# A change to a kernel

A Trainium2 kernel in raw Bass. Each change is traced through the code before it is run; then its result is given, and at the end why.

## The inputs

From the reference program:

~~~python
D_MODEL = 1024
BATCH = 1
SEQ = 256
DEPTH = 2
GRID_W = 64
CTX_LEN = 256
EPS = 1e-6
CONV_DIM = 512
CONV_WIDTH = 31
MLSTM_HEADS = 4
MLSTM_QK = 64
MLSTM_V = 128
MLSTM_CHUNK = 64
AB_SIZES = (CONV_DIM, CONV_DIM, MLSTM_HEADS * MLSTM_QK, MLSTM_HEADS * MLSTM_QK,
            MLSTM_HEADS * MLSTM_V, MLSTM_HEADS * MLSTM_V, 4 * MLSTM_HEADS)
AB_IN = sum(AB_SIZES)
AB_OUT = CONV_DIM + MLSTM_HEADS * MLSTM_V
MLA_HEADS = 16
MLA_Q_LORA = 512
MLA_KV_LORA = 256
MLA_NOPE = 64
MLA_ROPE = 32
MLA_V = 64
MLA_QK = MLA_NOPE + MLA_ROPE
MLA_IN = MLA_Q_LORA + MLA_KV_LORA + MLA_ROPE
ROPE_BASE = 10000.0
ATTN_BLOCK = 128
FFN_DIM = 2816
FFN_CONV_WIDTH = 3
HEAD_DIM = 64
ROPE_THETA = 10000.0
SWA_HEADS = 16
SWA_KV_HEADS = 4
SWA_WINDOW = 128
SWA_BLOCK = 128
SWA_Q = SWA_HEADS * HEAD_DIM
SWA_KV = SWA_KV_HEADS * HEAD_DIM
SWA_IN = SWA_Q + 2 * SWA_KV
NSA_HEADS = 16
NSA_KV_HEADS = 4
CMP_LEN = 32
CMP_STRIDE = 16
CMP_HIDDEN = 256
SEL_BLOCK = 64
SEL_TOPN = 16
NSA_WINDOW = 512
def setup_inputs(seed=0):
    out = dict(first_inputs(seed))
    for name, value in second_inputs(seed + 1).items():
        if name != "x":
            out[name + "_2"] = value
    return out
def setup_inputs(seed=0):
    import zlib
    import numpy as np
    out = dict(_drawn_inputs(seed))
    spreads = {}
    factors = {'ab_conv_b': 6.993,
     'ab_ln_b': 8.0,
     'ab_head_gain': 3.324,
     'mla_q_norm': 7.595,
     'mla_kv_norm': 4.507,
     'mla_q_gain': 8.0,
     'mla_k_gain': 8.0,
     'ffn_conv_b': 6.928,
     'a_sinks_2': 22.32,
     'b_cmp_pos_k_2': 8.0,
     'b_cmp_pos_v_2': 3.825,
     'b_cmp_k_w1_2': 4.328,
     'b_cmp_k_w2_2': 3.83}
    for name, (base, spread) in spreads.items():
        noise = np.random.default_rng([zlib.crc32(name.encode()), seed]).standard_normal(out[name].shape)
        drawn = base * np.exp(spread * noise) if base else spread * noise
        out[name] = jnp.asarray(drawn.astype(out[name].dtype))
    for name, factor in factors.items():
        out[name] = (out[name] * factor).astype(out[name].dtype)
    return out
~~~

## The kernel

This version passes the check below. Parts that the changes do not touch are left out, as marked.

~~~python
import math
import numpy as np
import concourse.bass as bass
from concourse import mybir
from concourse.alu_op_type import AluOpType as ALU
F32 = mybir.dt.float32
F32R = mybir.dt.float32r
BF16 = mybir.dt.bfloat16
U32 = mybir.dt.uint32
ACT = mybir.ActivationFunctionType
AX = mybir.AxisListType
P = 128
D = 1024
KD = D // P
T = 256
# ... lines 16 to 30 left out
ADA_CHUNKS = 6 * D // 512
EXTRA = (2 * T - 1) // (P + 1)
# ... lines 33 to 39 left out
UNIT = KD * P
# ... lines 41 to 43 left out
DQ = D // DUNIT
# ... lines 45 to 54 left out
BASE = {}
# ... lines 56 to 78 left out
def program(nc, stream, table, x_in, out, upto=None):
# ... lines 80 to 96 left out
    ps = nc.alloc_psum_tensor("ps", [P, 8, 512], F32)
# ... lines 98 to 111 left out
    masks_ready, slot_read, out_stored = sem("masks_ready"), sem("slot_read"), sem("out_stored")
# ... lines 113 to 143 left out
    def slots_read(eng, stage, n):
        eng.wait_ge(slot_read, BASE[stage] + n)
# ... lines 146 to 148 left out
    parts = nc.alloc_sbuf_tensor("parts", [P, PARTS], F32R)
    class Cut:
        def __init__(self, name, stage, W, nu):
# ... lines 152 to 154 left out
            self.x_lead = parts[:, 0:at].rearrange("p (k t) -> p k t", k=KD)
            self.x_rest = parts[:, at:2 * at].rearrange("p (k t) -> p k t", k=KD)
            w = parts[:, 2 * at:2 * at + 2 * nb * UNIT].rearrange("p (a b k c) -> p a b k c", a=2, b=nb, k=KD)
            self.w_lead, self.w_rest = w[:, 0], w[:, 1]
            self.G = Signals("cut", name + "_cut", x_lead=KD, x_rest=KD, lead=nu, rest=nu // 2, product=nu)
        def lead(self, act, g):
            if g >= self.nu:
                return
            n = BASE[self.stage] + g // UPS
            act.eng.wait_ge(weights_ready[n % NS], 16 * (n // NS + 1))
            if g >= self.buffers:
                self.G.wait(act.eng, "product", g - self.buffers + 1)
            nc.scalar.activation(self.w_lead[:, g % self.buffers], units(ring[:, n % NS, :])[:, g % UPS], ACT.Copy)\
              .then_inc(self.G["lead"], 1)
        def rest(self, dve, g):
            if g >= self.nu:
                return
            n = BASE[self.stage] + g // UPS
            self.G.wait(dve.eng, "lead", g + 1)
            nc.vector.tensor_tensor(self.w_rest[:, g % self.buffers], units(ring[:, n % NS, :])[:, g % UPS],
                                    self.w_lead[:, g % self.buffers].bitcast(F32), ALU.subtract)\
              .then_inc(slot_read if g % UPS == UPS - 1 else self.G["rest"], 1)
        def input_lead(self, act, k, src):
            nc.scalar.activation(self.x_lead[:, k, :], src, ACT.Copy).then_inc(self.G["x_lead"], 1)
        def input_rest(self, dve, k, src):
            self.G.wait(dve.eng, "x_lead", k + 1)
            nc.vector.tensor_tensor(self.x_rest[:, k, :], src, self.x_lead[:, k, :].bitcast(F32), ALU.subtract)\
              .then_inc(self.G["x_rest"], 1)
        def unit(self, pe, g, dst, t0=0):
            if g % UPS == UPS - 1:
                slots_read(pe.eng, self.stage, g // UPS + 1)
            else:
                assert pe.slots.n == BASE[self.stage] + g // UPS
                pe.slots.n += 1
                self.G.wait(pe.eng, "rest", g // UPS + 1)
            wl, wr = self.w_lead[:, g % self.buffers], self.w_rest[:, g % self.buffers]
            for k in range(KD):
                if g == 0:
                    self.G.wait(pe.eng, "x_rest", k + 1)
                xl, xr = self.x_lead[:, k, t0:], self.x_rest[:, k, t0:]
# ... lines 195 to 220 left out
    def ada_products(pe, layer, first, count):
        if first == 0:
# ... lines 223 to 225 left out
        for s in range(first, first + count):
# ... lines 227 to 234 left out
            mm.then_inc(slot_read, 1)
    def ada_turns(pe, layer, first, count):
        for chunk in range(first, first + count):
# ... lines 238 to 246 left out
    def ada_rows_out(eng, copy, layer, first, count):
        for chunk in range(first, first + count):
# ... lines 249 to 311 left out
    def mixer0():
# ... lines 313 to 338 left out
        def tensor(pe):
# ... lines 340 to 348 left out
            mm.then_inc(slot_read, 1)
            for s, banks in enumerate([(5, 6), (0, 1)]):
# ... lines 351 to 357 left out
                mm.then_inc(slot_read, 1)
            eng.wait_ge(sem("conv_in_ready"), 4)
            eng.wait_ge(sem("m_qk_ready"), 2)
            for s in range(2):
# ... lines 362 to 366 left out
                mm.then_inc(slot_read, 1)
# ... lines 368 to 370 left out
            for s, banks in enumerate([(0, 1), (4, 2)]):
# ... lines 372 to 376 left out
                mm.then_inc(slot_read, 1)
# ... lines 378 to 427 left out
        def scalar(act):
            eng = act.eng
            C.lead(act, 0)
# ... lines 431 to 433 left out
            C.lead(act, 1)
            for b in range(4):
                for c in range(2):
                    C.lead(act, 2 * b + C.buffers + c)
# ... lines 438 to 448 left out
            for n, bank in enumerate((5, 6, 0, 1)):
                slots_read(eng, "ab", 6 + n // 2)
                nc.scalar.activation(qk[:, n, :], ps[:, bank, :], ACT.Copy,
                                     scale=(1.0 if n < 2 else QK_M ** -0.5)).then_inc(sem("m_qk_ready"), 1)
            slots_read(eng, "ab", 9)
            for t, bank in enumerate((2, 3, 5, 6)):
                nc.scalar.activation(v1[:, t, :, 0:V_M], ps[:, bank, :].rearrange("p (h v) -> p h v", h=HEADS_M),
                                     ACT.Copy).then_inc(sem("m_v_ready"), 1)
# ... lines 457 to 460 left out
            nc.scalar.activation(gcol[:, :, :], ps[:, 3, :].rearrange("p (t r) -> p t r", t=4), ACT.Copy)\
# ... lines 462 to 466 left out
            for i in range(2 * HEADS_M):
# ... lines 468 to 480 left out
                ada_rows_out(eng, lambda o, v: nc.scalar.activation(o, v, ACT.Copy), 1,
# ... lines 482 to 500 left out
        def vector(dve):
            eng = dve.eng
            eng.wait_ge(sem("m_borders_ready"), 1)
            C.rest(dve, 0)
            for k in range(KD):
                C.input_rest(dve, k, h[:, k, :])
            C.rest(dve, 1)
            for b in range(4):
                for c in range(2):
                    C.rest(dve, 2 * b + C.buffers + c)
# ... lines 511 to 518 left out
            dve.add(nc.vector.tensor_tensor(mx, mx, lfs, ALU.subtract))
# ... lines 520 to 532 left out
            for r in (f, g):
                dve.add(nc.vector.tensor_tensor(rows[r, :], gi[r, :], cum[r, :], ALU.subtract))
# ... lines 535 to 543 left out
            nc.vector.scalar_tensor_tensor(rows[32:36, :], cum[f, :], -1.0, mx[f, :], ALU.mult, ALU.subtract)
            nc.vector.scalar_tensor_tensor(rows[96:100, :], cum[g, :], -1.0, mx[g, :], ALU.mult, ALU.subtract)\
# ... lines 546 to 608 left out
            for b in range(4):
                nc.vector.tensor_tensor(u[:, b, :], u[:, b, :], ps[:, 7, :], ALU.subtract)\
# ... lines 611 to 628 left out
    def out_proj(name, plan, c0, ready, layer=None, gate=None, src=None):
# ... lines 630 to 636 left out
        def scalar(act):
            for g in range(2):
                C.lead(act, g)
# ... lines 640 to 642 left out
            for g in range(2, KD):
                C.lead(act, g)
        def vector(dve):
            for g in range(2):
                C.rest(dve, g)
            for k in range(KD):
                C.input_rest(dve, k, src[:, k, c0:NTOK])
            for g in range(2, C.buffers):
                C.rest(dve, g)
            for m in range(KD):
                C.rest(dve, m + C.buffers)
# ... lines 654 to 667 left out
    def ffn(name, nblk, c0, conv, layer, gate, src_ready, src):
# ... lines 669 to 679 left out
        def tensor(pe):
# ... lines 681 to 687 left out
            for q in range(DQ):
                if q >= 2:
                    R.wait(pe.eng, "x", 2 * (q - 1))
                for f in range(nblk):
# ... lines 692 to 697 left out
                    if n % DPS == DPS - 1:
                        mm.then_inc(slot_read, 1)
        def scalar(act):
            C.lead(act, 0)
# ... lines 702 to 704 left out
            for g in range(1, C.buffers):
                C.lead(act, g)
            for f in range(nblk):
                for c in range(2):
                    C.lead(act, 2 * f + C.buffers + c)
# ... lines 710 to 719 left out
        def vector(dve):
            C.rest(dve, 0)
            for k in range(KD):
                C.input_rest(dve, k, src[:, k, c0:NTOK])
            for g in range(1, C.buffers):
                C.rest(dve, g)
            for f in range(nblk):
                for c in range(2):
                    C.rest(dve, 2 * f + C.buffers + c)
# ... lines 729 to 749 left out
    def attention(name, n_it, scores, segments, factors, values, exp_scale, before):
# ... lines 751 to 787 left out
        def scalar(act):
            for step in range(n_it + 2):
# ... lines 790 to 805 left out
                if step >= 2:
                    it = step - 2
                    head, i = it // TT, it % TT
                    if head % 2 == 1 and i == TT - 1:
                        G.wait(act.eng, "out", it + 1)
                        nc.scalar.activation(h[:, head // 2, T:NTOK], ps[:, 6 + (head // 2) % 2, 0:T], ACT.Copy)\
# ... lines 812 to 870 left out
    def mla_proj():
# ... lines 872 to 892 left out
        S = lambda s: sem(f"mla_{s}")
        def tensor(pe):
            eng = pe.eng
            for s in range(2):
# ... lines 897 to 903 left out
                mm.then_inc(slot_read, 1)
# ... lines 905 to 909 left out
            mm.then_inc(slot_read, 1)
# ... lines 911 to 927 left out
            for n in range(3):
# ... lines 929 to 933 left out
                mm.then_inc(slot_read, 1)
            w0 = pe.slots.take().rearrange("p (n k c) -> p n k c", n=2, k=2)
            w1 = pe.slots.take().rearrange("p (n k c) -> p n k c", n=2, k=2)
            for n in range(len(tiles)):
                if n + 1 < len(tiles) and tiles[n + 1][0] == "k":
# ... lines 939 to 944 left out
                    for c in range(4):
# ... lines 946 to 951 left out
                        else:
                            mm.then_inc(slot_read, 1)
# ... lines 954 to 961 left out
        def scalar(act):
# ... lines 963 to 969 left out
            nc.scalar.activation(kr[:, :, :], ps[:, 6, 0:4 * ROPE].rearrange("p (t c) -> p t c", t=4), ACT.Copy)\
# ... lines 971 to 975 left out
            for n in range(3):
                slots_read(eng, "mla_uq", n + 1)
                for t in range(2):
                    nc.scalar.activation(q_raw[:, t, n * 512:(n + 1) * 512], ps[:, 2 * n + t, :], ACT.Copy)\
                      .then_inc(S("q_raw"), 1)
            def fill(n):
# ... lines 982 to 985 left out
                if kind == "q":
                    eng.wait_ge(S("q_raw"), 6)
                    nc.scalar.activation(tile.rearrange("p h c -> p (h c)"), q_raw[:, t, :], ACT.Copy)\
                      .then_inc(S("tile"), 1)
                else:
                    for c in range(4):
                        ukv_chunk_done(eng, t, c)
                        nc.scalar.activation(tile[:, 4 * c:4 * c + 4, 0:NOPE],
                                             ps[:, c, :].rearrange("p (h c) -> p h c", h=4)[:, :, 0:NOPE], ACT.Copy)\
                          .then_inc(S("k_taken"), 1)
                    nc.scalar.activation(tile[:, :, NOPE:QK_MLA], kr[:, t:t + 1, :].to_broadcast([P, H_MLA, ROPE]),
                                         ACT.Copy).then_inc(S("tile"), 1)
# ... lines 998 to 1021 left out
        def turned_out(eng, unit, n, c):
# ... lines 1023 to 1026 left out
            if unit is nc.scalar:
                if 4 * n + c:
                    eng.wait_ge(S("turned"), 4 * n + c)
                nc.scalar.activation(dst, src, ACT.Copy).then_inc(S("turned"), 1)
# ... lines 1031 to 1033 left out
        def vector(dve):
# ... lines 1035 to 1051 left out
            for n, (kind, t) in enumerate(tiles):
# ... lines 1053 to 1074 left out
                else:
# ... lines 1076 to 1085 left out
                    nc.vector.tensor_tensor(r1, tm[:, 0], tm[:, 1], ALU.subtract)
# ... lines 1087 to 1102 left out
    def layer_norm(name, after, which):
# ... lines 1104 to 1116 left out
        def vector(dve):
            after(dve.eng, KD)
            G.wait(dve.eng, "mean", 1)
            for k in range(KD):
                nc.vector.tensor_tensor(cen[:, k, :], x[:, k, T:NTOK], ps[:, 0, 0:T], ALU.subtract)\
# ... lines 1122 to 1141 left out
    def swa():
# ... lines 1143 to 1150 left out
        S = lambda s: sem(f"swa_{s}")
# ... lines 1152 to 1155 left out
        def tensor(pe):
# ... lines 1157 to 1166 left out
            mm.then_inc(slot_read, 1)
            rotate_tensor(pe, name, jobs, lambda n: pe.eng.wait_ge(S("copied"), 10), (4, 5, 6, 7))
        def scalar(act):
            C.lead(act, 0)
# ... lines 1171 to 1173 left out
            for g in range(1, C.buffers):
                C.lead(act, g)
            for b in range(10):
                C.lead(act, b + C.buffers)
                C.done(act.eng, b + 1)
                dst = q[:, b, :] if b < 8 else k[:, b - 8, :]
                nc.scalar.activation(dst, ps[:, b % 8, 0:T], ACT.Copy).then_inc(S("copied"), 1)
            slots_read(act.eng, "swa_in", 6)
            for t in range(TT):
                nc.scalar.activation(v[:, t, :], ps[:, 2 + t, 0:T], ACT.Copy).then_inc(S("v"), 1)
        def vector(dve):
            C.rest(dve, 0)
            for k in range(KD):
                C.input_rest(dve, k, x[:, k, T:NTOK])
            for g in range(1, 10):
                C.rest(dve, g)
# ... lines 1190 to 1240 left out
    def nsa():
# ... lines 1242 to 1258 left out
        S = lambda s: sem(f"nsa_{s}")
# ... lines 1260 to 1273 left out
        def tensor(pe):
# ... lines 1275 to 1280 left out
            for s in range(2):
# ... lines 1282 to 1286 left out
                mm.then_inc(slot_read, 1)
# ... lines 1288 to 1295 left out
            for n in range(2):
# ... lines 1297 to 1299 left out
                for m in range(2):
# ... lines 1301 to 1304 left out
                    mm.then_inc(slot_read, 1)
# ... lines 1306 to 1319 left out
        def scalar(act):
            eng = act.eng
            C.lead(act, 0)
# ... lines 1323 to 1325 left out
            for g in range(1, C.buffers):
                C.lead(act, g)
            for b in range(16):
                C.lead(act, b + C.buffers)
                C.done(eng, b + 1)
                dst = q[:, b, :] if b < 8 else kvs[:, (b - 8) // 2, b % 2, :]
                nc.scalar.activation(dst, ps[:, b % 8, 0:T], ACT.Copy).then_inc(S("copied"), 1)
            slots_read(eng, "nsa_in", 10)
            for t in range(TT):
                nc.scalar.activation(v[:, t, :, :], ps[:, t, :].rearrange("p (n c) -> p n c", n=2), ACT.Copy)\
# ... lines 1336 to 1344 left out
            nc.scalar.activation(kcc, ps[:, 3, 0:NB], ACT.Copy).then_inc(S("kcc"), 1)
            eng.wait_ge(S("vcc_done"), 1)
            nc.scalar.activation(vcc[0:NCMP, :, :], ps[0:NCMP, 2, 0:KV2 * HD].rearrange("p (g c) -> p g c", g=KV2),
                                 ACT.Copy).then_inc(S("vcc"), 1)
        def vector(dve):
            eng = dve.eng
            C.rest(dve, 0)
            for k in range(KD):
                C.input_rest(dve, k, x[:, k, T:NTOK])
            for g in range(1, 16):
                C.rest(dve, g)
# ... lines 1356 to 1399 left out
        att = attention("nsa", H2 * TT, scores, segments, factors, values, HD ** -0.5,
                        before)
        return dict(name=name, tensor=tensor, scalar=scalar, vector=vector), att
    def moe():
        NR = NEXP + EXTRA
        NU, ND = F2, F2 * D // SLOT
        NSL = NU + ND
        GRP = 4
        NG = NU // GRP
        FAR = 1e6
        x_tok, hid, t1, hT, S_, Sg, GT, y, lg, mx8, ix8, pick, gate, RK, GV, sel, part, sm = carve(
            TT * D, F2 * P, 2 * GRP * P, 2 * GRP * P, TT * P, TT * P, T, D, TT * NEXP, TT * NEXP, TT * NEXP,
            2 * TT * NEXP, TT * NEXP, TT * (NR + 1), TT * (NR + 1), EXTRA * NEXP, EXTRA * NEXP, 96)
        x_tok = x_tok.rearrange("p (t k c) -> p t k c", t=TT, k=KD)
        CUTS, NC = 4, 2 * NU
        x_lead = parts[:, 0:UNIT].rearrange("p (k s) -> p k s", k=KD)
        x_rest = parts[:, UNIT:2 * UNIT].rearrange("p (k s) -> p k s", k=KD)
        w_cut = parts[:, 2 * UNIT:(2 + 2 * CUTS) * UNIT].rearrange("p (a b k c) -> p a b k c", a=2, b=CUTS, k=2)
        hid = hid.rearrange("p (f s) -> p f s", f=F2)
        t1 = t1.rearrange("p (b c) -> p b c", b=2)
        hT = hT.rearrange("p (b c) -> p b c", b=2)
        S_ = S_.rearrange("p (t s) -> p t s", t=TT)
        Sg = Sg.rearrange("p (t s) -> p t s", t=TT)
        lg = lg.rearrange("p (t e) -> p t e", t=TT)
        mx8 = mx8.rearrange("p (t e) -> p t e", t=TT)
        ix8u = ix8.bitcast(U32).rearrange("p (t e) -> p t e", t=TT)
        pick = pick.rearrange("p (n t e) -> p n t e", n=2, t=TT)
        gate = gate.rearrange("p (t e) -> p t e", t=TT)
        RK = RK.rearrange("p (t r) -> p t r", t=TT)
        GV = GV.rearrange("p (t r) -> p t r", t=TT)
        sel = sel.rearrange("p (j e) -> p j e", j=EXTRA)
        part = part.rearrange("p (j e) -> p j e", j=EXTRA)
        rounds_u = nc.alloc_sbuf_tensor("rounds", [P, 1 + EXTRA], U32)
        first = BASE["moe"]
        S = lambda s: sem(f"moe_{s}")
        iota8 = col("iota")[:, 0:NEXP]
        def round_count(eng):
            eng.wait_ge(S("rounds"), 1)
            return eng.value_load(rounds_u[0:1, 0:1], min_val=NEXP, max_val=NR)
        def extra_slots(sync):
            sp = sync.eng
            n = round_count(sp)
            with sp.If(n > NEXP):
                with sp.Fori(NEXP, n) as r:
                    e = sp.value_load(rounds_u[0:1, bass.ds(r - (NEXP - 1), 1)], min_val=0, max_val=NEXP - 1)
                    for i in range(NSL):
                        s = (first + i) % NS
                        sp.wait_ge(slot_read, r * NSL + (first + i + 1 - NS))
                        sp.dma_start(ring[:, s, :],
                                     stream[bass.ds(e * NSL + (first + i), 1), :, :].rearrange("o p c -> (o p) c"))\
                          .then_inc(weights_ready[s], 16)
        def gather(eng):
            for k in range(KD):
                for t in range(TT):
                    mm = nc.tensor.matmul(ps[:, 2 + k // 4, (k % 4) * P:(k % 4 + 1) * P], x_tok[:, t, k, :],
                                          S_[:, t, :], start=(t == 0), stop=(t == TT - 1))
            mm.then_inc(S("gathered"), 1)
        def tensor(pe):
            eng = pe.eng
            rw = col("router").rearrange("p (k e) -> p k e", k=KD)
            for k in range(KD):
                signals["ln3"].wait(eng, "x", k + 1)
            for t in range(TT):
                for k in range(KD):
                    mm = nc.tensor.matmul(ps[:, 7, t * NEXP:(t + 1) * NEXP], x[:, k, T + t * P:T + (t + 1) * P],
                                          rw[:, k, :], start=(k == 0), stop=(k == KD - 1))
            mm.then_inc(S("logits"), 1)
            for t in range(TT):
                for k in range(KD):
                    mm = nc.tensor.transpose(ps[:, 2 + 2 * t + k // 4, (k % 4) * P:(k % 4 + 1) * P],
                                             x[:, k, T + t * P:T + (t + 1) * P], ident)
                mm.then_inc(S("x_turn"), 1)
            eng.wait_ge(S("picked"), 1)
            R = ps[:, 7, 64:64 + 3 * NEXP].rearrange("p (n e) -> p n e", n=3)
            for c, ops in enumerate([[("before", 0)], [("before", 1), ("over1024", 0)],
                                     [("over1024", 0), ("over1024", 1)]]):
                ops = [(m, n, t) for m, t in ops for n in range(2)]
                for j, (m, n, t) in enumerate(ops):
                    mm = nc.tensor.matmul(R[:, c, :], col(m), pick[:, n, t, :], start=(j == 0), stop=(j == len(ops) - 1))
            mm.then_inc(S("ranked"), 1)
# ... lines 1480 to 1486 stand in the diff
                    return ring[:, (first + i) % NS, :]
                def hidden_turn(g):
                    eng.wait_ge(S("hidden"), r * NG + (g + 1))
# ... lines 1490 to 1496 stand in the diff
                eng.wait_ge(S("x_rest"), r * 2 + 2)
                for g in range(NG):
                    if g >= 2:
                        eng.wait_ge(S("hidden"), r * NG + (g - 1))
                    for i in range(8 * g, 8 * g + 8):
                        if i % 2:
                            eng.wait_ge(slot_read, r * NSL + (first + i // 2 + 1))
                        else:
                            eng.wait_ge(S("rest"), r * NU + (i // 2 + 1))
                        dst = ps[:, 2 * (g % 2) + i // 4 % 2, :]
                        for m in range(2):
                            k = 2 * (i % 4) + m
                            wl, wr = w_cut[:, 0, i % CUTS, m, :], w_cut[:, 1, i % CUTS, m, :]
                            nc.tensor.matmul(dst, x_lead[:, k, :], wl, start=(k == 0), stop=False)
# ... lines 1511 to 1526 stand in the diff
                        w = slot(NU + f // 2).rearrange("p (f c) -> p f c", f=2)
                    for c in range(2):
                        mm = nc.tensor.matmul(ps[:, 4 + c, :], hid[:, f, :], w[:, f % 2, c * 512:(c + 1) * 512],
# ... lines 1530 to 1546 stand in the diff
            nc.scalar.activation(lg[:, :, :], ps[:, 7, 0:TT * NEXP].rearrange("p (t e) -> p t e", t=TT), ACT.Copy)\
              .then_inc(S("lg"), 1)
            for t in range(TT):
                eng.wait_ge(S("x_turn"), t + 1)
                nc.scalar.activation(x_tok[:, t, :, :], ps[:, 2 + 2 * t:4 + 2 * t, :].rearrange("p a (k c) -> p (a k) c", c=P),
# ... lines 1552 to 1557 stand in the diff
                    if i >= NC:
                        return
                    q = first + i // 2
                    eng.wait_ge(weights_ready[q % NS], r * (16 * NSL // NS) + 16 * (q // NS + 1))
                    if i >= CUTS:
                        eng.wait_ge(S("product"), r * NC + (i - CUTS + 1))
                    nc.scalar.activation(w_cut[:, 0, i % CUTS], ring[:, q % NS, (i % 2) * UNIT:(i % 2 + 1) * UNIT]
                                         .rearrange("p (k c) -> p k c", k=2), ACT.Copy).then_inc(S("lead"), 1)
                def hidden_out(g):
                    eng.wait_ge(S("turn"), r * NG + (g + 1))
# ... lines 1568 to 1581 stand in the diff
                    eng.wait_ge(S("product"), r * NC + 8 * (g + 1))
                    if g >= 2:
                        eng.wait_ge(S("hidden"), r * NG + (g - 1))
                    nc.scalar.activation(t1[:, g % 2, :], ps[:, 2 * (g % 2), :], ACT.Silu).then_inc(S("silu"), 1)
                    if g >= 1:
                        hidden_out(g - 1)
                    if g == 3:
# ... lines 1589 to 1596 stand in the diff
            ins.then_inc(signal, 1)
        def vector(dve):
            eng = dve.eng
            eng.wait_ge(S("lg"), 1)
            for t in range(TT):
                dve.add(nc.vector.max(mx8[:, t, :], lg[:, t, :]))
            dve.settle()
            for t in range(TT):
                dve.add(nc.vector.max_index(ix8u[:, t, :], mx8[:, t, :], lg[:, t, :]))
            dve.settle()
            nc.vector.tensor_tensor(sm[:, 0:2], mx8[:, :, 1], mx8[:, :, 0], ALU.subtract).then_inc(S("diff"), 1)
            dve.add(nc.vector.tensor_copy(sm[:, 4:8].rearrange("p (t n) -> p t n", t=TT), ix8u[:, :, 0:2]))
            dve.settle()
            for t in range(TT):
                for m in range(2):
                    ins = nc.vector.tensor_scalar(pick[:, m, t, :], iota8, sm[:, 4 + 2 * t + m:5 + 2 * t + m], None,
                                                  ALU.is_equal)
            ins.then_inc(S("picked"), 1)
            eng.wait_ge(S("picked"), 1)
            eng.wait_ge(S("exp"), 1)
            dve.add(nc.vector.tensor_scalar(sm[:, 8:10], sm[:, 2:4], 1.0, None, ALU.add))
            dve.settle()
            dve.add(nc.vector.reciprocal(sm[:, 10:12], sm[:, 8:10]))
            dve.settle()
            dve.add(nc.vector.tensor_tensor(sm[:, 12:14], sm[:, 10:12], sm[:, 2:4], ALU.mult))
            dve.settle()
            for t in range(TT):
                dve.add(nc.vector.tensor_scalar(gate[:, t, :], pick[:, 0, t, :], sm[:, 10 + t:11 + t], None, ALU.mult))
            dve.settle()
            for t in range(TT):
                dve.add(nc.vector.scalar_tensor_tensor(GV[:, t, 0:NEXP], pick[:, 1, t, :], sm[:, 12 + t:13 + t],
                                                       gate[:, t, :], ALU.mult, ALU.add))
            dve.settle()
            dve.add(nc.vector.tensor_tensor(gate[:, :, :], pick[:, 0, :, :], pick[:, 1, :, :], ALU.add))
            dve.settle()
            dve.add(nc.vector.tensor_scalar(gate[:, :, :], gate[:, :, :], -FAR, FAR, ALU.mult, ALU.add))
            dve.add(nc.vector.memset(RK[:, :, NR:NR + 1], FAR))
            dve.add(nc.vector.memset(GV[:, :, NR:NR + 1], 0.0))
            dve.settle()
            eng.wait_ge(S("ranked"), 1)
            R = ps[:, 7, 64:64 + 3 * NEXP].rearrange("p (n e) -> p n e", n=3)
            dve.add(nc.vector.scalar_tensor_tensor(RK[:, :, 0:NEXP], R[:, 0:2, :], float(D), gate[:, :, :],
                                                   ALU.mult, ALU.add))
            ovf, num, zero = sm[:, 24:32], sm[:, 32:40], sm[:, 40:48]
            dve.add(nc.vector.tensor_scalar(ovf, R[:, 2, :], float(D), P + 0.5, ALU.mult, ALU.is_gt))
            dve.add(nc.vector.memset(zero, 0.0))
            dve.settle()
            select(slice(0, 1), S("sel"))
            dve.add(nc.vector.tensor_tensor_scan(num, ovf, zero, 0.0, ALU.add, ALU.add))
            dve.settle()
            for j in range(EXTRA):
                dve.add(nc.vector.scalar_tensor_tensor(sel[:, j, :], num, float(j + 1), ovf, ALU.is_equal, ALU.mult))
            dve.settle()
            dve.add(nc.vector.tensor_scalar(sm[:, 48:49], num[:, NEXP - 1:NEXP], float(NEXP), None, ALU.add))
            def chosen(row, out_):
                dve.add(nc.vector.tensor_tensor(part[:, :, :], sel[:, :, :], row.to_broadcast([P, EXTRA, NEXP]), ALU.mult))
                dve.settle()
                dve.add(nc.vector.tensor_reduce(out_, part[:, :, :], AX.X, ALU.add))
                dve.settle()
            chosen(iota8.rearrange("p (o e) -> p o e", o=1), sm[:, 49:49 + EXTRA])
            nc.vector.tensor_copy(rounds_u[:, :], sm[:, 48:49 + EXTRA]).then_inc(S("rounds"), 1)
            for t in range(TT):
                chosen(RK[:, t:t + 1, 0:NEXP], sm[:, 56:56 + EXTRA])
                dve.add(nc.vector.tensor_scalar(RK[:, t, NEXP:NR], sm[:, 56:56 + EXTRA], float(P), None, ALU.subtract))
                chosen(GV[:, t:t + 1, 0:NEXP], GV[:, t, NEXP:NR])
            dve.settle()
            signals["ln3"].wait(eng, "x", KD)
# ... lines 1664 to 1669 stand in the diff
                    if i >= NC:
                        return
                    eng.wait_ge(S("lead"), r * NC + (i + 1))
                    nc.vector.tensor_tensor(w_cut[:, 1, i % CUTS],
                                            ring[:, (first + i // 2) % NS, (i % 2) * UNIT:(i % 2 + 1) * UNIT]
                                            .rearrange("p (k c) -> p k c", k=2),
# ... lines 1676 to 1689 stand in the diff
                ins.then_inc(S("sg"), 1)
                for g in range(NG):
                    for j in range(8):
                        rest(8 * g + CUTS + j)
                    eng.wait_ge(S("silu"), r * NG + (g + 1))
                    if g >= 2:
# ... lines 1696 to 1711 stand in the diff
    def add(*items):
        for s in items:
            stages.append(s)
    def done(name, key):
        return lambda eng, n=None: signals[name].wait(eng, key, KD if n is None else n)
    def mixer0_ready(eng):
        eng.wait_ge(sem("mix0_cat"), 4)
        eng.wait_ge(sem("mix0_cat_h"), 4)
    def moe_ready(eng, n):
        eng.wait_ge(sem("moe_x"), n)
    add(start(), ada0())
    add(modulate("mix0_mod", 0, 0, 0, lambda eng: eng.wait_ge(x_ready, 16)), mixer0())
    add(out_proj("mix0_out", "ab_out", 0, mixer0_ready, 0, 2))
    add(modulate("ffn0_mod", 0, 0, 3, done("mix0_out", "x")))
    add(ffn("ffn0", FC, 0, True, 0, 5, lambda act, k: h_block_ready(act, "ffn0_mod", 0, k), h))
    add(modulate("mla_mod", 1, 0, 0, done("ffn0", "x")), mla_proj(), mla_attention())
    add(out_proj("mla_out", "mla_out", T, done("mla_att", "pair"), 1, 2))
    add(modulate("ffn1_mod", 1, T, 3, done("mla_out", "x")))
    add(ffn("ffn1", FC, T, True, 1, 5, lambda act, k: h_block_ready(act, "ffn1_mod", T, k), h))
    add(*swa())
    add(out_proj("swa_out", "swa_out", T, done("swa", "pair")))
    add(layer_norm("ln1", done("swa_out", "x"), 0))
    add(ffn("swiglu", F2, T, False, None, None, lambda act, k: signals["ln1"].wait(act.eng, "x", k + 1), x))
    add(layer_norm("ln2", done("swiglu", "x"), 1))
    add(*nsa())
    add(out_proj("nsa_out", "nsa_out", T, done("nsa", "pair")))
    add(layer_norm("ln3", done("nsa_out", "x"), 2))
    add(moe())
    add(layer_norm("ln4", moe_ready, 3))
    final = "ln4"
    used = NSLOT
    if upto is not None:
        n = [s["name"] for s in stages].index(upto[0])
        stages = stages[:n + 1]
        final, used = upto[1], upto[2]
    class Engine:
        def __init__(self, eng, steps):
            self.eng = eng
            own = Steps(eng, steps)
            self.add, self.settle = own.add, own.settle
            self.slots = Slots(eng)
    def run(engine, part):
        for s in stages:
            if part in s:
                s[part](engine)
    with nc.Block() as block:
        @block.sync
        def _(sp):
            sp.dma_start(tab[:, :], table[:, 0:NRES]).then_inc(table_ready, 16)
            sp.dma_start(arena[:, ARENA - NTAB + NRES:ARENA], table[:, NRES:NTAB]).then_inc(sem("start_masks_in"), 16)
            sp.dma_start(ring[:, 0, :], stream[0]).then_inc(weights_ready[0], 16)
            sp.dma_start(x[:, :, :], x_in).then_inc(x_ready, 16)
            for s in range(1, NS):
                sp.dma_start(ring[:, s, :], stream[s]).then_inc(weights_ready[s], 16)
            with sp.Fori(1, used // NS) as r:
                for s in range(NS):
                    sp.wait_ge(slot_read, r * NS + (s + 1 - NS))
                    sp.dma_start(ring[:, s, :], stream[bass.ds(r * NS + s, 1), :, :].rearrange("o p c -> (o p) c"))\
                      .then_inc(weights_ready[s], 16)
            for n in range(used // NS * NS, used):
                sp.wait_ge(slot_read, n + 1 - NS)
                sp.dma_start(ring[:, n % NS, :], stream[n]).then_inc(weights_ready[n % NS], 16)
            run(Engine(sp, "sync_steps"), "sync")
            signals[final].wait(sp, "x", KD)
            sp.dma_start(out, x[:, :, T:NTOK] if upto is None else x[:, :, :]).then_inc(out_stored, 16)
            sp.wait_ge(out_stored, 16)
        @block.tensor
        def _(pe):
            run(Engine(pe, "tensor_steps"), "tensor")
        @block.scalar
        def _(act):
            run(Engine(act, "scalar_steps"), "scalar")
        @block.vector
        def _(dve):
            run(Engine(dve, "vector_steps"), "vector")
        @block.gpsimd
        def _(pool):
            run(Engine(pool, "gpsimd_steps"), "gpsimd")
def blocks(w):
    k, m = w.shape[0] // P, w.shape[1] // P
# ... lines 1792 to 1806 left out
def weight_stream(i):
# ... lines 1808 to 1810 left out
    gp = np.zeros((D, P), ab.dtype)
# ... lines 1812 to 1819 left out
    parts = {
# ... lines 1821 to 1837 left out
        "moe": sum(([rows_of(w[0][e][:, c:c + 512], 4) for c in range(0, FF2, 512)
# ... lines 1839 to 1856 left out
def resident_table(i):
# ... lines 1858 to 1927 left out
    put("before", np.where(a < b, 1.0 / D, 0.0))
# ... lines 1929 to 1931 left out
def kernel(**inputs):
# ... lines 1933 to 1947 left out
    return np.ascontiguousarray(y.transpose(2, 1, 0).reshape(1, T, D))
~~~

## The check

Each version is built for the chip and then run in the instruction-level simulator with its race detector on. The run must end, and the outputs must be finite and agree with the reference within bounds. A version can fail by a data race, a semaphore race, a deadlock, NaN or inf, wrong values, a read of memory that it has not written, or a refusal by the build. The simulator fills memory that was never written with NaN and refuses most reads of bytes that still belong to an earlier tile.

## Change 1, to the kernel above

~~~diff
--- before.py
+++ after.py
@@ -1480,7 +1480,21 @@
             eng.wait_ge(S("x_tok"), 2)
             eng.wait_ge(S("sel"), 1)
             gather(eng)
+            eng.wait_ge(S("GT"), 1)
+            for c in range(2):
+                mm = nc.tensor.matmul(ps[:, 4 + c, 0:512], GT[:, 0:P], x_tok[:, 0, 4 * c:4 * c + 4, :], start=True, stop=True)
+            mm.then_inc(S("zeroed"), 1)
             n = round_count(eng)
+            def spread(r):
+                eng.wait_ge(S("GT"), r + 1)
+                eng.wait_ge(S("y_act"), r + 1)
+                eng.wait_ge(S("y_dve"), r + 1)
+                for j in range(4):
+                    for m in range(2):
+                        c = (2 * j + m) * P
+                        mm = nc.tensor.matmul(ps[:, (6, 7, 4, 5)[j], m * T:(m + 1) * T], y[:, c:c + P], GT[:, :],
+                                              start=True, stop=True)
+                    mm.then_inc(S("spread"), 1)
             with eng.Fori(0, n) as r:
                 def slot(i):
                     eng.wait_ge(weights_ready[(first + i) % NS], r * (16 * NSL // NS) + 16 * ((first + i) // NS + 1))
@@ -1490,7 +1504,7 @@
                     if g:
                         eng.wait_ge(S("hid"), r * NG + g)
                     else:
-                        eng.wait_ge(S("sum"), r * 4 + 2)
+                        eng.wait_ge(S("sum"), r * 4 + 4)
                     for j in range(GRP):
                         mm = nc.tensor.transpose(ps[:, 7, j * P:(j + 1) * P], hT[:, g % 2, j * P:(j + 1) * P], ident)
                     mm.then_inc(S("turn"), 1)
@@ -1511,16 +1525,21 @@
                             nc.tensor.matmul(dst, x_lead[:, k, :], wr, start=False, stop=False)
                             mm = nc.tensor.matmul(dst, x_rest[:, k, :], wl, start=False, stop=(k == KD - 1))
                         mm.then_inc(S("product"), 1)
-                    if g >= 1:
+                    if g == 0:
+                        spread(r)
+                    else:
                         hidden_turn(g - 1)
                     if g == 2:
                         eng.wait_ge(S("sg"), r + 1)
                         for t in range(TT):
                             mm = nc.tensor.transpose(ps[:, 6, t * P:(t + 1) * P], Sg[:, t, :], ident)
                         mm.then_inc(S("sg_turn"), 1)
+                eng.wait_ge(S("sum"), r * 4 + 6)
                 for f in range(F2):
                     if f == F2 // 2:
                         hidden_turn(NG - 1)
+                        eng.wait_ge(S("sel"), r + 2)
+                        gather(eng)
                     if f % GRP == 0:
                         eng.wait_ge(S("hid"), r * NG + (f // GRP + 1))
                     if f % 2 == 0:
@@ -1530,17 +1549,7 @@
                                               start=(f == 0), stop=(f == F2 - 1))
                     if f % 2 == 1:
                         mm.then_inc(slot_read, 1)
-                eng.wait_ge(S("sel"), r + 2)
-                gather(eng)
-                eng.wait_ge(S("GT"), r + 1)
-                eng.wait_ge(S("y_act"), r + 1)
-                eng.wait_ge(S("y_dve"), r + 1)
-                for j in range(4):
-                    for m in range(2):
-                        c = (2 * j + m) * P
-                        mm = nc.tensor.matmul(ps[:, (6, 7, 4, 5)[j], m * T:(m + 1) * T], y[:, c:c + P], GT[:, :],
-                                              start=True, stop=True)
-                    mm.then_inc(S("spread"), 1)
+            spread(n)
         def scalar(act):
             eng = act.eng
             eng.wait_ge(S("logits"), 1)
@@ -1552,6 +1561,16 @@
                                      ACT.Copy).then_inc(S("x_tok"), 1)
             eng.wait_ge(S("diff"), 1)
             nc.scalar.activation(sm[:, 2:4], sm[:, 0:2], ACT.Exp).then_inc(S("exp"), 1)
+            def tokens_lead(m, r):
+                eng.wait_ge(S("gathered"), r + 1)
+                nc.scalar.activation(x_lead[:, 4 * m:4 * m + 4, :], ps[:, 2 + m, :].rearrange("p (k s) -> p k s", k=4),
+                                     ACT.Copy).then_inc(S("x_lead"), 1)
+            def outputs(r):
+                eng.wait_ge(S("zeroed"), 1)
+                eng.wait_ge(slot_read, r * NSL + first)
+                nc.scalar.activation(y[:, 0:512], ps[:, 4, :], ACT.Copy).then_inc(S("y_act"), 1)
+            for m in range(2):
+                tokens_lead(m, 0)
             n = round_count(eng)
             with eng.Fori(0, n) as r:
                 def lead(i):
@@ -1568,14 +1587,9 @@
                     nc.scalar.activation(hid[:, GRP * g:GRP * g + GRP, :],
                                          ps[:, 7, :].rearrange("p (j s) -> p j s", j=GRP), ACT.Copy)\
                       .then_inc(S("hid"), 1)
-                lead(0)
-                lead(1)
-                eng.wait_ge(S("gathered"), r + 1)
-                for m in range(2):
-                    nc.scalar.activation(x_lead[:, 4 * m:4 * m + 4, :], ps[:, 2 + m, :].rearrange("p (k s) -> p k s", k=4),
-                                         ACT.Copy).then_inc(S("x_lead"), 1)
-                lead(2)
-                lead(3)
+                for i in range(CUTS):
+                    lead(i)
+                outputs(r)
                 for g in range(NG):
                     for j in range(8):
                         lead(8 * g + CUTS + j)
@@ -1589,8 +1603,9 @@
                         eng.wait_ge(S("sg_turn"), r + 1)
                         nc.scalar.activation(GT[:, :], ps[:, 6, 0:T], ACT.Copy).then_inc(S("GT"), 1)
                 hidden_out(NG - 1)
-                eng.wait_ge(slot_read, r * NSL + (first + NSL))
-                nc.scalar.activation(y[:, 0:512], ps[:, 4, :], ACT.Copy).then_inc(S("y_act"), 1)
+                for m in range(2):
+                    tokens_lead(m, r + 1)
+            outputs(n)
         def select(r, signal):
             for t in range(TT):
                 ins = nc.vector.tensor_scalar(S_[:, t, :], col("iota"), RK[:, t, r], None, ALU.is_equal)
@@ -1664,6 +1679,25 @@
             for m in range(2):
                 nc.vector.tensor_scalar(x[:, 4 * m:4 * m + 4, 0:T], x[:, 4 * m:4 * m + 4, T:NTOK], ALPHA, None,
                                         ALU.mult).then_inc(S("sum"), 1)
+            nc.vector.memset(GT[:, :], 0.0).then_inc(S("GT"), 1)
+            def tokens_rest(m, r):
+                eng.wait_ge(S("x_lead"), r * 2 + (m + 1))
+                nc.vector.tensor_tensor(x_rest[:, 4 * m:4 * m + 4, :], ps[:, 2 + m, :].rearrange("p (k s) -> p k s", k=4),
+                                        x_lead[:, 4 * m:4 * m + 4, :].bitcast(F32), ALU.subtract)\
+                  .then_inc(S("x_rest"), 1)
+            def outputs(r):
+                eng.wait_ge(S("zeroed"), 1)
+                eng.wait_ge(slot_read, r * NSL + first)
+                nc.vector.tensor_copy(y[:, 512:D], ps[:, 5, :]).then_inc(S("y_dve"), 1)
+            def sums(r):
+                eng.wait_ge(S("sum"), r * 4 + 2)
+                for j in range(4):
+                    eng.wait_ge(S("spread"), r * 4 + (j + 1))
+                    acc = x[:, 2 * j:2 * j + 2, 0:T]
+                    nc.vector.tensor_tensor(acc, ps[:, (6, 7, 4, 5)[j], :].rearrange("p (m t) -> p m t", m=2), acc,
+                                            ALU.add).then_inc(S("sum"), 1)
+            for m in range(2):
+                tokens_rest(m, 0)
             n = round_count(eng)
             with eng.Fori(0, n) as r:
                 def rest(i):
@@ -1676,14 +1710,10 @@
                                             w_cut[:, 0, i % CUTS].bitcast(F32), ALU.subtract)\
                       .then_inc(slot_read if i % 2 else S("rest"), 1)
                 rest(0)
-                rest(1)
-                for m in range(2):
-                    eng.wait_ge(S("x_lead"), r * 2 + (m + 1))
-                    nc.vector.tensor_tensor(x_rest[:, 4 * m:4 * m + 4, :], ps[:, 2 + m, :].rearrange("p (k s) -> p k s", k=4),
-                                            x_lead[:, 4 * m:4 * m + 4, :].bitcast(F32), ALU.subtract)\
-                      .then_inc(S("x_rest"), 1)
-                rest(2)
-                rest(3)
+                eng.wait_ge(slot_read, r * NSL + first)
+                for i in range(1, CUTS):
+                    rest(i)
+                outputs(r)
                 for t in range(TT):
                     ins = nc.vector.tensor_scalar(Sg[:, t, :], col("iota"), RK[:, t, bass.ds(r, 1)],
                                                   GV[:, t, bass.ds(r, 1)], ALU.is_equal, ALU.mult)
@@ -1696,16 +1726,14 @@
                         eng.wait_ge(S("turn"), r * NG + (g - 1))
                     nc.vector.tensor_tensor(hT[:, g % 2, :], t1[:, g % 2, :], ps[:, 2 * (g % 2) + 1, :], ALU.mult)\
                       .then_inc(S("hidden"), 1)
+                    if g == 0:
+                        sums(r)
                 select(bass.ds(r + 1, 1), S("sel"))
-                eng.wait_ge(slot_read, r * NSL + (first + NSL))
-                nc.vector.tensor_copy(y[:, 512:D], ps[:, 5, :]).then_inc(S("y_dve"), 1)
-                eng.wait_ge(S("sum"), r * 4 + 2)
-                for j in range(4):
-                    eng.wait_ge(S("spread"), r * 4 + (j + 1))
-                    acc = x[:, 2 * j:2 * j + 2, 0:T]
-                    nc.vector.tensor_tensor(acc, ps[:, (6, 7, 4, 5)[j], :].rearrange("p (m t) -> p m t", m=2), acc,
-                                            ALU.add).then_inc(S("sum"), 1)
-            eng.wait_ge(S("sum"), n * 4 + 2)
+                for m in range(2):
+                    tokens_rest(m, r + 1)
+            outputs(n)
+            sums(n)
+            eng.wait_ge(S("sum"), n * 4 + 6)
             for k in range(KD):
                 nc.vector.tensor_copy(x[:, k, T:NTOK], x[:, k, 0:T]).then_inc(S("x"), 1)
         return dict(name="moe", tensor=tensor, scalar=scalar, vector=vector, sync=extra_slots)
~~~

### Trace

1. Hunks in order.
- PE before the loop: two matmuls of `GT[:, 0:P]` by `x_tok` into banks 4 and 5, new semaphore `zeroed`, and a helper `spread(r)`.
- `hidden_turn(0)`: its `sum` wait goes from 4r+2 to 4r+4.
- PE in the loop: `spread(r)` moves to g=0. A `sum` wait of 4r+6 precedes the down matmuls, and `gather` moves to f = F2//2. The tail block goes, and `spread(n)` follows the loop.
- Scalar: `tokens_lead(m, r)` (banks 2, 3 to `x_lead`) runs before the loop and at each round's end; `outputs(r)` (bank 4 to y) runs after the first four leads and after the loop.
- Vector: memset of GT; `tokens_rest`, `outputs` (bank 5), `sums`; a `slot_read` wait after `rest(0)`; `sums(r)` after g=0; a final wait of 4n+6.

2. Counter bases by hand.
- `GT`: the memset gives 1 and each round's scalar copy adds 1, so entering round r it is r+1, and `spread(r)` waits for r+1.
- `y_act` and `y_dve`: `outputs(r)` brings each to r+1.
- `spread`: 4 per call, and `sums(r)` waits for 4r+j+1.
- `sum`: two initial increments, then 4 per `sums`. Entering `sums(r)` it is 4r+2, leaving it is 4r+6. After `sums(n)` it is 4n+6, the final wait.
- `gathered`: 1 before the loop and r+2 after round r, against waits of 1 and (r+1)+1.
- `x_lead` and `x_rest`: 2 before round 0, against a PE wait of 2r+2.
- `sel`: 1, then r+2 at the end of round r. All agree.

3. Is round 0 fed with defined data? PE waits `x_tok` 2, `sel` 1 and `GT` 1. Banks 4 and 5 held the t=1 transposes, which scalar has read once `x_tok` is 2. Each matmul is [128,128] by 4·128 = 512 columns into one bank, `start=True`. GT is zero and `x_tok` finite, so y becomes zero and `spread(0)` adds zero. `outputs(0)` waits `zeroed` 1, and `spread(0)` waits `y_act` and `y_dve` 1, so both y halves are written before PE reads them. The operands are SBUF tiles already used by matmuls, and the output is one full bank. The Trainium skill's page on PSUM bounds a matmul output by one bank, which holds here.

4. Can `slot_read` be met by the wrong increment? Vector increments it for odd i, PE for odd f. Vector's `rest(0)` increments `rest` only; then `eng.wait_ge(slot_read, r * NSL + first)` holds `rest(1)` until all PE increments of round r-1 have landed. PE's first down increment follows its own products, whose last odd wait is r·NSL+first+NU. The two sources therefore alternate in ordered blocks. Scalar's `outputs(r)` wait for r·NSL+first is met by PE's last increment for r≥1, and by earlier stages for r=0. The added line closes it.

5. Are the `w_cut` buffers free when the next round's leads start, given that the end-of-round `slot_read` wait is gone? `lead(0..3)` has no product wait. In the g loop scalar waited `product >= r*NC + 8*(g+1)`; at g = NG-1 that is r·NC+8·NG. Since NC = 2·NU = 8·NG, all reads of round r are finished. Vector's `rest(0)` follows the new lead, so it inherits that.

6. Could `x_lead` and `x_rest` be overwritten under PE? `tokens_lead(m, r+1)` waits `gathered` r+2, set by a PE matmul after every product of round r. The Trainium skill's page on TensorE says matmuls start and end in program order. `tokens_rest` waits `x_lead`, so it is later still. Scalar can be on bank 3 while vector is on bank 2: separate banks.

7. Banks 2 and 3 for the early gather. The odd g products used them; `hidden_turn(NG-1)` just before waits `hidden` r·NG+NG, which follows both the silu and the vector multiply. PE's next write there, at g=1 of round r+1, follows its `x_rest` wait of 2(r+1)+2. No overlap remains.

8. Banks 6, 7, 4, 5 under `spread(r)` at g=0.
- Bank 6: its last reader is the GT copy, covered by `GT` r+1. The next Sg transposes, at g=2, come after `hidden_turn(0)` in g=1, which waited 4r+4, so the read of j=0 is over.
- Bank 7: its last `hid` copy was awaited in the previous down loop. In round 0 its readers were the lg copy and the R reads, ordered by `sel` 1. The sum over j=1 brings `sum` to 4r+4, exactly the `hidden_turn(0)` wait.
- Banks 4 and 5: `y_act` and `y_dve` cover the copies, and the down matmuls wait 4r+6, after j=3.

9. GT, y, hid, hT and Sg rewrites.
- GT is copied after `sg_turn` r+1, a PE instruction after `spread(r)`.
- y is rewritten after `slot_read` r·NSL+first, later on PE than `spread(r-1)`.
- hid in round r follows scalar's `outputs(r)` wait, so all down reads are over.
- hT at g=0,1 and Sg are written after vector's same wait.
- t1 at g=0,1 follows `hidden_out(NG-1)`, whose turn waited for every `hidden`.
- S_ is rewritten by `select` after the round's last `hidden`, past the gather that read it.

10. Does a cycle arise? At g=0 vector's `rest(4..11)` needs `lead(11)`, which needs product r·NC+8, the last product PE makes before `spread(r)`. Vector's and scalar's `outputs(r)` come before their g loops, so `spread` can run. Then silu, `hidden(0)` and `sums(r)` follow, and vector goes on to `rest(12)` for PE's g=1 products. At f = F2//2 PE waits `sel` r+2; vector has its last `hidden` and issues `select` with no further wait. Scalar finishes `hidden_out(NG-1)`, then waits for the gather. The down loop's remaining `hid` waits are served by that copy. PE does not depend on the tokens until the next round.

11. Last trip. With n up to NR, `select` uses column n ≤ NR, and RK has NR+1 columns. The unused tokens are still converted, and `x` reaches the next stage only after vector's `tokens_rest(m, n-1+1)`, so ln4's PE writes come later. `outputs(n)` waits n·NSL+first, `spread(n)` waits n+1 on each input, and `sums(n)` completes before the copy to x. Contributions of rounds 0..n-1 enter in `spread(1..n)`, each with GT of its own round, since GT r+1 is awaited before use and overwritten only at g=3.

12. Weighing. No access was found unordered and no counter off. The riskiest new access is PE's reuse of bank 7 in `hidden_turn(0)` after the moved spread; the 4r+4 wait closes it. Close behind is the early vector increment of `slot_read`, closed by the wait after `rest(0)`. A small doubt stays on the builder's handling of the 3-D moving operand and on left-out lines such as the semaphore allocator. The forecast is a pass.

Verdict before the run: it passes the check (chance of passing: 85 in 100).

### Result

The version passed the check.

## Why change 1 passed

A near version failed with a semaphore race:

~~~text
SemaphoreRace: DVE (I-16241) increments semaphore 103:slot_read from 253 to 254 and is not ordered after SP (I-16658)'s wait for it >= 252, which can be met by PE (I-10164) (incremented it to 252) and also by this update: on hardware the wait may pass after either.
~~~

From that version to this one:

~~~diff
--- before.py
+++ after.py
@@ -1710,5 +1710,7 @@
                                             w_cut[:, 0, i % CUTS].bitcast(F32), ALU.subtract)\
                       .then_inc(slot_read if i % 2 else S("rest"), 1)
-                for i in range(CUTS):
+                rest(0)
+                eng.wait_ge(slot_read, r * NSL + first)
+                for i in range(1, CUTS):
                     rest(i)
                 outputs(r)
~~~

The easiest break is `slot_read`, which both PE (`if f % 2 == 1: mm.then_inc(slot_read, 1)`) and vector (`.then_inc(slot_read if i % 2 else S("rest"), 1)`) raise, while SP waits on it before each refill of `ring`, in the stream loops under `block.sync` and in `extra_slots`; the message does not say which of these waits it names.

Before the change, vector ended each round with `eng.wait_ge(slot_read, r * NSL + (first + NSL))` ahead of its y copy, so its next odd rest came after PE's down increments. The change moves that copy into `outputs(r)`, after the first rests of the next round. In the near version, with `for i in range(CUTS): rest(i)`, `rest(1)` could raise `slot_read` while PE's last increments were outstanding.

The message shows this: a DVE update, 253 to 254, is not ordered after SP's wait for >= 252, which PE's increment or that update could meet. The rule, two unordered increments able to satisfy one wait, comes from the message. That the DVE update is an odd rest is likely; the message gives no source line.

Here `eng.wait_ge(slot_read, r * NSL + first)` stands between `rest(0)`, which raises only `S("rest")`, and `rest(1)`. At round r that value includes every PE increment of round r-1, so vector's updates come strictly after them. Chip behaviour of either version: not run.

The trace in hindsight. The forecast was right. Step 4 decided it: it found the two sources of `slot_read` and the line between `rest(0)` and `rest(1)` that separates them, though it did not follow SP's wait, where the near version's race was reported. The recounted values hold: `sum` 4r+2 to 4r+6, `product` r·NC+8·NG with NC = 8·NG, and `lead(11)` needing product r·NC+8.

The pass settles step 12's doubts for the build and simulator: the 3-D moving operand was accepted, and the left-out semaphore allocator caused no failure. Other steps leaned on unprinted lines too: step 4 on the earlier stages' count of `slot_read` at r=0, and step 11 on ln4's tensor part.

To carry over. When a copy that carried an end-of-round semaphore wait moves into the next round, check every increment of that semaphore that the wait used to hold back. If two engines raise it, each engine's first increment must still be ordered after the other's block, or after every wait which that block serves and which the increment could also meet.
